# A change to a kernel

A Trainium2 kernel in Tile. Each change is traced through the code before it is run; then its result is given, and at the end why.

## The inputs

From the reference program:

~~~python
D_MODEL = 1024
BATCH = 1
SEQ = 256
DEPTH = 1
DEC_BATCH = 1
DEC_SEQ = 1024
PAST_LEN = 512
GRID_W = 64
MIX_WIDTH = D_MODEL
H_A = 4
DK_A = MIX_WIDTH // 8
DV_A = MIX_WIDTH // 8
H_B = 4
D_HEAD_B = MIX_WIDTH // 16
D_FF = ((8 * D_MODEL // 3 + 127) // 128) * 128
HGRN_CHUNK = 32
Q_BLOCK = 128
ROPE_THETA = 10000.0
N_MOD = 9
EPS = 1e-6
kernel_name = "hymba_hgrn2_diffattn_macaron_dit_step"
_drawn_inputs = setup_inputs
def setup_inputs(seed: int = 0) -> dict:
    key = jax.random.key(seed)
    ks = jax.random.split(key, 24)
    f32 = jnp.float32
    def nrm(k, shape, s=1.0):
        return s * jax.random.normal(k, shape, f32)
    mix_in = 3 * H_A * DK_A + 2 * H_A * DV_A + 3 * H_B * 2 * D_HEAD_B
    mix_out = H_A * DV_A + H_B * 2 * D_HEAD_B
    return {
        "x_prompt": nrm(ks[0], (BATCH, SEQ, D_MODEL)),
        "x_sample": nrm(ks[1], (DEC_BATCH, DEC_SEQ, D_MODEL)),
        "c": nrm(ks[2], (DEC_BATCH, D_MODEL)),
        "cache_attn_k": nrm(ks[3], (DEC_BATCH, DEPTH, PAST_LEN, H_B, 2, D_HEAD_B)),
        "cache_attn_v": nrm(ks[4], (DEC_BATCH, DEPTH, PAST_LEN, H_B, 2 * D_HEAD_B), 0.5),
        "state_hgrn": nrm(ks[5], (DEC_BATCH, DEPTH, 2, H_A, DK_A, DV_A), 0.5),
        "c_ctx": nrm(ks[6], (D_MODEL,)),
        "w_ada": nrm(ks[7], (DEPTH, D_MODEL, N_MOD * D_MODEL), 0.5 * D_MODEL ** -0.5),
        "b_ada": nrm(ks[8], (DEPTH, N_MOD * D_MODEL), 0.02),
        "norm_ffn1": 1.0 + nrm(ks[9], (DEPTH, D_MODEL), 0.05),
        "w_ffn1_in": nrm(ks[10], (DEPTH, D_MODEL, 2 * D_FF), D_MODEL ** -0.5),
        "w_ffn1_out": nrm(ks[11], (DEPTH, D_FF, D_MODEL), D_FF ** -0.5),
        "norm_mix": 1.0 + nrm(ks[12], (DEPTH, D_MODEL), 0.05),
        "w_mix_in": nrm(ks[13], (DEPTH, D_MODEL, mix_in), D_MODEL ** -0.5),
        "w_mix_out": nrm(ks[14], (DEPTH, mix_out, D_MODEL), mix_out ** -0.5),
        "hgrn_lb_logits": nrm(ks[15], (DEPTH + 1, H_A * DK_A), 0.5),
        "hgrn_out_norm": 1.0 + nrm(ks[16], (DEPTH, DV_A), 0.05),
        "attn_q_norm": 1.0 + nrm(ks[17], (DEPTH, D_HEAD_B), 0.05),
        "attn_k_norm": 1.0 + nrm(ks[18], (DEPTH, D_HEAD_B), 0.05),
        "attn_lambda": nrm(ks[19], (DEPTH, 4, D_HEAD_B), 0.1),
        "attn_subln": 1.0 + nrm(ks[20], (DEPTH, 2 * D_HEAD_B), 0.05),
        "norm_ffn2": 1.0 + nrm(ks[21], (DEPTH, D_MODEL), 0.05),
        "w_ffn2_in": nrm(ks[22], (DEPTH, D_MODEL, 2 * D_FF), D_MODEL ** -0.5),
        "w_ffn2_out": nrm(ks[23], (DEPTH, D_FF, D_MODEL), D_FF ** -0.5),
    }
def setup_inputs(seed=0):
    import zlib
    import numpy as np
    out = dict(_drawn_inputs(seed))
    spreads = {}
    factors = {'cache_attn_k': 5.979,
     'cache_attn_v': 4.99,
     'state_hgrn': 8.0,
     'norm_ffn1': 7.363,
     'hgrn_out_norm': 7.363,
     'attn_q_norm': 8.0,
     'attn_lambda': 8.0,
     'attn_subln': 5.978,
     'norm_ffn2': 7.132}
    for name, (base, spread) in spreads.items():
        noise = np.random.default_rng([zlib.crc32(name.encode()), seed]).standard_normal(out[name].shape)
        drawn = base * np.exp(spread * noise) if base else spread * noise
        out[name] = __import__('jax').numpy.asarray(drawn.astype(out[name].dtype))
    for name, factor in factors.items():
        out[name] = (out[name] * factor).astype(out[name].dtype)
    return out
~~~

## The kernel

This version passes the check below. Parts that the changes do not touch are left out, as marked.

~~~python
from collections import deque
from contextlib import ExitStack
import numpy as np
import concourse.bass as bass
import concourse.tile as tile
from concourse import mybir
F32 = mybir.dt.float32
F32R = mybir.dt.float32r
U8 = mybir.dt.uint8
AF = mybir.ActivationFunctionType
ALU = mybir.AluOpType
AX = mybir.AxisListType
PSUM = bass.MemoryType.PSUM
DRAM = bass.MemoryType.DRAM
P = 128
D = 1024
KD = D // P
NS, NP, NC = 1024, 256, 512
NT = NS + NP
TT = NT // P
FF = 2816
NF = FF // P
EPS = 1e-6
LAM_INIT = 0.2
CH = [(0, 512), (512, 512), (1024, 256)]
COND = [0, 0, 1]
FGROUPS = [(f, f + 1) for f in range(0, NF, 2)]
def sub(a, off, dims):
    return bass.AP(tensor=a.tensor, offset=a.offset + off,
                   ap=[list(a.ap[0])] + [list(d) for d in dims])
class Engine:
    def __init__(self, tc, eng):
        self.tc, self.eng, self.pinned = tc, eng, False
    def __getattr__(self, name):
        f = getattr(self.eng, name)
        def call(*a, **k):
            r = f(*a, **k)
            if self.pinned and r is not None:
                self.tc.keep_in_program_order(r)
            return r
        return call
class Engines:
    def __init__(self, tc):
        for n in ("tensor", "vector", "scalar", "gpsimd", "sync"):
            setattr(self, n, Engine(tc, getattr(tc.nc, n)))
    def pin(self, *names):
        for n in ("tensor", "vector", "scalar", "gpsimd", "sync"):
            getattr(self, n).pinned = n in names
class Kern:
    def __init__(self, tc, ins, outs):
        self.tc, self.nc, self.i, self.o = tc, Engines(tc), ins, outs
        self.wq, self.wready, self.side = deque(), deque(), []
        self.h, self.hgen = [None] * 3, [None] * 3
    def pool(self, name, space=None, side=None):
        kw = {} if space is None else {"space": space}
        if space != DRAM:
            kw["reuse_waits"] = "tile"
        if side is not None:
            kw["side"] = side
        return self.tc.tile_pool(name=name, bufs=1, **kw)
    def bank(self, name, cols=512, ps=None):
        pool, bufs = ps or self.ps
        t = pool.tile([P, 512], F32, tag="b", bufs=bufs, name=name)
        return t[:, :cols]
    def wload(self):
        nc = self.nc
        src, name = self.wq.popleft()
        shape = list(src.shape)
        raw = self.wp.tile(shape, F32, tag="wr", bufs=2, name=name + "r")
        nc.sync.dma_start(raw, src)
        hi = self.wp.tile(shape, F32R, tag="wh", bufs=4, name=name + "h")
        nc.scalar.copy(hi, raw)
        lo = self.wp.tile(shape, F32R, tag="wl", bufs=4, name=name + "l")
        nc.gpsimd.tensor_tensor(lo, raw, hi.bitcast(F32), op=ALU.subtract)
        self.wready.append((hi, lo))
    def ahead(self, n):
        while len(self.wready) < n and self.wq:
            self.wload()
    def wpop(self):
        self.ahead(1)
        return self.wready.popleft()
    def wcols(self, w, k0, nk, col, m, name):
        self.wq.append((w[0, k0 * P:(k0 + nk) * P, col:col + m].rearrange("(k p) m -> p k m", p=P), name))
    def tick(self):
        for g in list(self.side):
            if next(g, self) is self:
                self.side.remove(g)
    def finish(self, g):
        if g in self.side:
            for _ in g:
                pass
            self.side.remove(g)
    def finish_all(self):
        while self.side:
            self.tick()
    def mm3(self, out, pairs):
        nc = self.nc
        n = len(pairs)
        for j, (sh, sl, mh, ml) in enumerate(pairs):
            nc.tensor.matmul(out, sh, mh, start=j == 0, stop=False)
            nc.tensor.matmul(out, sh, ml, start=False, stop=False)
            nc.tensor.matmul(out, sl, mh, start=False, stop=j == n - 1)
    def setup(self, cp, tp):
        nc, i = self.nc, self.i
        cc = tp.tile([16, P], F32, tag="cc", bufs=1, name="cc")
        nc.scalar.dma_start(cc[0:8, :], i["c"].rearrange("o (r c) -> (o r) c", c=P))
        nc.scalar.dma_start(cc[8:16, :], i["c_ctx"].rearrange("(r c) -> r c", c=P))
        self.ident = cp.tile([P, P], F32, name="ident")
        nc.sync.dma_start(self.ident, i["c_ident"])
        self.ones = cp.tile([P, P], F32, name="ones")
        nc.gpsimd.memset(self.ones, 1.0)
        self.nh = cp.tile([P, 8], F32, name="nh")
        nc.gpsimd.memset(self.nh, -0.5)
        vec = tp.tile([104, P], F32, tag="vec", bufs=1, name="vec")
# ... lines 115 to 118 left out
        cs = tp.tile([16, P], F32, tag="cs", bufs=1, name="cs")
# ... lines 120 to 122 left out
        self.cst = cp.tile([P, KD, 2, 16], F32, name="cst")
# ... lines 124 to 127 left out
        self.vt = cp.tile([P, 104], F32, name="vt")
        nc.vector.tensor_copy(self.vt, pv)
        dl = cp.tile([P, 4], F32, name="dl")
        nc.vector.tensor_tensor(dl, self.vt[:, 96:100], self.vt[:, 100:104], op=ALU.subtract)
        tau = cp.tile([P, 4], F32, name="tau")
        nc.scalar.activation(tau, dl, AF.Tanh, scale=0.5)
        self.c0 = cp.tile([P, 4], F32, name="c0")
        nc.vector.tensor_scalar(self.c0, tau, 0.25, 0.75, op0=ALU.mult, op1=ALU.add)
        self.c1 = cp.tile([P, 4], F32, name="c1")
        nc.vector.tensor_scalar(self.c1, tau, -0.25, 0.25, op0=ALU.mult, op1=ALU.add)
        self.c1n = cp.tile([P, 4], F32, name="c1n")
        nc.vector.tensor_scalar(self.c1n, tau, 0.25, -0.25, op0=ALU.mult, op1=ALU.add)
        self.mt = [cp.tile([P, KD, 2], F32, name=f"mt{j}") for j in range(9)]
        self.sv = {}
        self.cp = cp
    def ada(self, tp, j, bufs):
        nc, i = self.nc, self.i
        ws = []
        def load(k):
            w = tp.tile([P, D], F32, tag="wada", bufs=bufs, name=f"wada{j}_{k}")
            nc.sync.dma_start(w, i["w_ada"][0, k * P:(k + 1) * P, j * D:(j + 1) * D])
            ws.append(w)
# ... lines 150 to 160 left out
        m = tp.tile([P, 256], F32, tag="wada", bufs=bufs, name=f"mada{j}")
# ... lines 162 to 169 left out
        if j in (1, 4, 7):
            s = self.cp.tile([P, KD, 2], F32, name=f"sv{j}")
# ... lines 172 to 176 left out
    def ada_block(self, tp, hp, b):
        nc, i = self.nc, self.i
        if b == 2:
            w = [hp.tile([P, KD, 256], F32, tag=t, name=f"wadb{t}") for t in ("hh2", "hl2")]
        else:
            w = hp.tile([P, 2, KD, 256], F32, tag=("hl1", "hh1")[b % 2], name=f"wadb{b}")
# ... lines 183 to 195 left out
        m = tp.tile([P, P], F32, tag="mada", bufs=2, name=f"madb{b}")
# ... lines 197 to 202 left out
        if b == 0:
            self.sv[0] = self.cp.tile([P, KD, 2], F32, name="sv1")
# ... lines 205 to 207 left out
    def load_x(self, c, rows):
        o, n = CH[c]
        self.rows[c] = rows
        for t, r in enumerate(rows):
            src = self.i["x_sample"][0][o + t * P:o + (t + 1) * P, :] if c < 2 else \
                self.i["x_prompt"][0][t * P:(t + 1) * P, :]
            self.nc.sync.dma_start(r, src)
    def x_sq(self, tp, c):
        ms = self.ms[c] = self.cp.tile([P, 2, 4], F32, name=f"ms{c}")
        for t, r in enumerate(self.rows[c]):
            for h in range(2):
                sq = tp.tile([P, 512], F32, tag="t", bufs=7, name=f"sqin{c}_{t}_{h}")
                self.nc.scalar.activation(sq, r[:, h * 512:(h + 1) * 512], AF.Square, accum_out=ms[:, h, t:t + 1])
    def x_T(self, xp, c):
        nc = self.nc
        n = CH[c][1]
        xt = self.x[c] = xp.tile([P, KD, n], F32, tag=f"x{c}", name=f"x{c}")
        for d in range(KD):
            b = self.bank(f"xt{c}_{d}", n)
            for t, r in enumerate(self.rows[c]):
                nc.tensor.transpose(b[:, t * P:(t + 1) * P], r[:, d * P:(d + 1) * P], self.ident)
            if d % 2 or c == 1:
                nc.vector.tensor_copy(xt[:, d], b)
            else:
                nc.scalar.copy(xt[:, d], b)
    def sumsq(self, tp, c, d):
        nc = self.nc
        n = CH[c][1]
        h = d // 4
        if d % 4 == 0:
            acc = tp.tile([P, n], F32, tag="t", bufs=7, name=f"sacc{c}_{h}")
            nc.scalar.activation(acc, self.x[c][:, d], AF.Square)
            self.acc[c] = [acc] if h == 0 else self.acc[c] + [acc]
        else:
            sq = tp.tile([P, n], F32, tag="t", bufs=7, name=f"sq{c}_{d}")
            nc.scalar.activation(sq, self.x[c][:, d], AF.Square)
            (nc.vector if h else nc.gpsimd).tensor_tensor(self.acc[c][h], self.acc[c][h], sq, op=ALU.add)
    def norm(self, tp, hp, c, which, ms=None, spill=None, step=4, lag=2):
# ... lines 246 to 259 left out
        m = tp.tile([P, 4], F32, tag="nm", bufs=2, name=f"nm{which}_{c}")
        nc.vector.tensor_scalar(m[:, :nt], ms[:, :nt], 1.0 / D, EPS, op0=ALU.mult, op1=ALU.add)
        r = tp.tile([P, 4], F32, tag="nr", bufs=2, name=f"nr{which}_{c}")
        nc.gpsimd.tensor_tensor(r[:, :nt], m[:, :nt], self.nh[:, :nt], op=ALU.pow)
        dg = tp.tile([P, nt, P], F32, tag="t", bufs=7, name=f"ndg{which}_{c}")
# ... lines 265 to 269 left out
        rb = self.bank(f"rb{which}_{c}", n)
        nc.tensor.matmul(rb, self.ones, dg.rearrange("p a b -> p (a b)"), start=True, stop=True)
        hi = hp.tile([P, KD, n], F32R, tag=f"hh{c}", name=f"hh{which}_{c}")
        lo = hp.tile([P, KD, n], F32R, tag=f"hl{c}", name=f"hl{which}_{c}")
        self.h[c] = hi, lo
        if not which:
            yield
        s, sh = self.sv[which], self.mt[3 * which]
        cd = COND[c]
        for d in range(KD):
            t = tp.tile([P, n], F32, tag="t", bufs=7, name=f"nt{which}_{c}_{d}")
            nc.vector.tensor_tensor(t, self.x[c][:, d], rb, op=ALU.mult)
            nc.scalar.activation(t, t, AF.Identity, scale=s[:, d, cd:cd + 1], bias=sh[:, d, cd:cd + 1])
            if d % 2:
                nc.vector.tensor_copy(hi[:, d], t)
                nc.vector.tensor_tensor(lo[:, d], t, hi[:, d].bitcast(F32), op=ALU.subtract)
            else:
                nc.scalar.copy(hi[:, d], t)
                nc.gpsimd.tensor_tensor(lo[:, d], t, hi[:, d].bitcast(F32), op=ALU.subtract)
            if d % step == step - 1 and d < KD - 1:
                yield
        if spill is not None:
            nc.sync.dma_start(spill[c], self.x[c])
    def start_norm(self, c, g):
        self.hgen[c] = g
        self.side.append(g)
    def need(self, c):
        if self.hgen[c] is not None:
            self.finish(self.hgen[c])
            self.hgen[c] = None
        return self.h[c]
    def ffn_units(self, win, wout, name):
        for fs in FGROUPS:
            for f in fs:
                self.wcols(win, 0, KD, f * P, P, f"{name}g{f}")
                self.wcols(win, 0, KD, FF + f * P, P, f"{name}u{f}")
            for f in fs:
                self.wq.append((wout[0, f * P:(f + 1) * P, :], f"{name}o{f}"))
    def ffn(self, tp, gp, g, name, done):
        nc = self.nc
        gt = {}
        def part_in(f, c, wg, wu):
# ... lines 312 to 315 left out
            s = tp.tile([P, n], F32, tag="t", bufs=7, name=f"{name}s{f}_{c}")
# ... lines 317 to 320 left out
            v = tp.tile([P, n], F32, tag="t", bufs=7, name=f"{name}v{f}_{c}")
            nc.vector.tensor_tensor(v, s, pu, op=ALU.mult)
            gh = gp.tile([P, n], F32R, tag=f"gh{f % 2}_{c}", name=f"{name}gh{f}_{c}")
            nc.scalar.copy(gh, v)
            gl = gp.tile([P, n], F32R, tag=f"gl{f % 2}_{c}", name=f"{name}gl{f}_{c}")
# ... lines 326 to 328 left out
        def part_out(fs, c, wo, last):
            n = CH[c][1]
            for d in range(KD):
                po = self.bank(f"{name}po{fs[0]}_{c}_{d}", n)
                ds = slice(d * P, (d + 1) * P)
                self.mm3(po, [(w[0][:, ds], w[1][:, ds], gt[f, c][0], gt[f, c][1]) for f, w in zip(fs, wo)])
                xx = self.x[c][:, d]
                nc.vector.scalar_tensor_tensor(xx, po, g[:, d, COND[c]:COND[c] + 1], xx, op0=ALU.mult, op1=ALU.add)
                if last:
                    done(c, d)
                if d % (2 if last else 4) == 1:
                    self.tick()
        for fs in FGROUPS[:-1]:
# ... lines 342 to 348 left out
            for c in range(3):
                part_out(fs, c, wo, False)
                if c == 0:
                    self.ahead(2)
# ... lines 353 to 361 left out
        wo = [self.wpop() for f in fs]
        part_out(fs, 0, wo, True)
        for c in range(1, 3):
            part_in(fs[1], c, wg, wu)
        self.ahead(2)
        for c in range(1, 3):
            part_out(fs, c, wo, True)
    def scratch(self, dp):
        self.v_d = dp.tile([P, TT, 512], F32, name="v_d")
        self.gs_d = dp.tile([P, TT, 512], F32, name="gs_d")
        self.va_d = dp.tile([P, TT, 512], F32, name="va_d")
        self.q_d = [dp.tile([P, 4, NT], F32, name=f"q_d{j}") for j in range(2)]
        self.k_d = [dp.tile([P, 4, 512 + NT], F32, name=f"k_d{j}") for j in range(2)]
        self.mo_d = [dp.tile([P, KD, NT], F32, name=f"mo_d{j}") for j in range(2)]
    def mix_consts(self, mp):
        nc, i = self.nc, self.i
        mf = self.apj.tile([P, 7, 64], F32, tag="qy", bufs=3, name="mf")
        nc.sync.dma_start(mf, i["c_mask"])
        self.mask0 = mp.tile([P, 64], F32, name="mask0")
        nc.vector.tensor_copy(self.mask0, mf[:, 0])
        self.mask = mp.tile([P, 6, 64], U8, name="mask")
        nc.vector.tensor_copy(self.mask, mf[:, 1:7])
        self.gam = mp.tile([P, P], F32, name="gam")
        nc.sync.dma_start(self.gam, i["hgrn_out_norm"][0].partition_broadcast(P))
        self.qg = mp.tile([P, 64], F32, name="qg")
        nc.sync.dma_start(self.qg, i["attn_q_norm"][0].partition_broadcast(P))
        nc.vector.tensor_scalar(self.qg, self.qg, -0.125, None, op0=ALU.mult)
        self.kg = mp.tile([P, 64], F32, name="kg")
        nc.sync.dma_start(self.kg, i["attn_k_norm"][0].partition_broadcast(P))
    def load_rope(self, mp, isk):
        self.rope = mp.tile([P, 2, 8, 64], F32, tag="rope", bufs=1, name=f"rope{isk}")
        self.nc.sync.dma_start(self.rope, self.i["c_rope"])
        r3 = self.rope.rearrange("p a t e -> p (a t) e")
        self.nc.gpsimd.tensor_tensor(r3, r3, sub(self.kg if isk else self.qg, 0, [(0, 16), (1, 64)]), op=ALU.mult)
    def tok_units(self, col, name):
        for kh in range(2):
            self.wcols(self.i["w_mix_in"], 4 * kh, 4, col, 256, f"{name}w{kh}")
    def proj_tok(self, name, emit):
        w = [self.wpop(), self.wpop()]
        for pr in range(TT // 2):
            for _ in self.proj_pair(w, name, emit, pr):
                self.tick()
            if pr == 0:
                self.ahead(2)
    def proj_pair(self, w, name, emit, pr):
        b = self.bank(f"{name}b{pr}")
        for j in range(2):
            t = 2 * pr + j
            hh, hl = self.need(t // 4)
            sl = slice(t % 4 * P, (t % 4 + 1) * P)
            self.mm3(b[:, j * 256:(j + 1) * 256],
                     [(hh[:, k, sl], hl[:, k, sl], w[k // 4][0][:, k % 4], w[k // 4][1][:, k % 4])
# ... lines 414 to 420 left out
    def proj_T(self, name, emit):
        w = self.wpop()
        for c, (o, n) in enumerate(CH):
            hh, hl = self.need(c)
            b = self.bank(f"{name}b{c}", n)
            self.mm3(b, [(w[0][:, k], w[1][:, k], hh[:, k], hl[:, k]) for k in range(KD)])
            emit(c, o, n, b)
            self.tick()
            if c == 0:
                self.ahead(3)
    def proj_v(self, ap, hp):
        nc = self.nc
        def emit(pr, b):
            st = ap.tile([P, 2, 256], F32, tag="s2", bufs=3, name=f"hv{hp}_{pr}")
            nc.scalar.copy(st.rearrange("p a b -> p (a b)"), b)
            nc.sync.dma_start(self.v_d[:, 2 * pr:2 * pr + 2, hp * 256:(hp + 1) * 256], st)
        self.proj_tok(f"hi{hp}", emit)
    def proj_g(self, ap, hp):
        nc = self.nc
        def emit(pr, b):
            st = ap.tile([P, 2, 256], F32, tag="s2", bufs=3, name=f"hg{hp}_{pr}")
            f = st.rearrange("p a b -> p (a b)")
            nc.scalar.activation(f, b, AF.Silu)
            nc.gpsimd.tensor_tensor(f.rearrange("p (a b) -> p a b", a=4), f.rearrange("p (a b) -> p a b", a=4),
                                    sub(self.gam, 0, [(0, 4), (1, P)]), op=ALU.mult)
            nc.sync.dma_start(self.gs_d[:, 2 * pr:2 * pr + 2, hp * 256:(hp + 1) * 256], st)
        self.proj_tok(f"hg{hp}", emit)
    def proj_av(self, ap, g):
        nc = self.nc
        def emit(pr, b):
            st = ap.tile([P, 2, 256], F32, tag="s2", bufs=3, name=f"av{g}_{pr}")
            nc.scalar.copy(st.rearrange("p a b -> p (a b)"), b)
            nc.sync.dma_start(self.va_d[:, 2 * pr:2 * pr + 2, g * 256:(g + 1) * 256], st)
            if pr == 4:
                nc.sync.dma_start(self.o["new_attn_v"][0, 0].rearrange("(t p) h e -> p t (h e)", p=P)
                                  [:, :, g * 256:(g + 1) * 256], st)
        return f"av{g}", emit
    def qk_T(self, ap, y, dst, g, col, name):
        nc = self.nc
# ... lines 460 to 464 left out
        hi = ap.tile([P, 512], F32R, tag="hl", bufs=4, name=name + "hi")
        nc.scalar.copy(hi, b)
        lo = ap.tile([P, 512], F32R, tag="hl", bufs=4, name=name + "lo")
        nc.vector.tensor_tensor(lo, b, hi.bitcast(F32), op=ALU.subtract)
        for s, d in ((hi, dst[0]), (lo, dst[1])):
            nc.sync.dma_start(d[:, 2 * g:2 * g + 2, col:col + 256], s.bitcast(F32).rearrange("p (a b) -> p a b", a=2))
    def proj_qk(self, ap, g, isk):
# ... lines 472 to 474 left out
        def emit(pr, b):
            n = f"{nm}{g}_{pr}"
            b3 = b.rearrange("p (a b) -> p a b", a=8)
            sq = ap.tile([P, 512], F32, tag="s2", bufs=3, name=n + "sq")
            nc.scalar.activation(sq, b, AF.Square)
            m = ap.tile([P, 8], F32, tag="qm", bufs=2, name=n + "m")
            nc.vector.reduce_sum(m, sq.rearrange("p (a b) -> p a b", a=8), axis=AX.X)
            nc.vector.tensor_scalar(m, m, 1.0 / 64, EPS, op0=ALU.mult, op1=ALU.add)
            r = ap.tile([P, 8], F32, tag="qr", bufs=2, name=n + "r")
            nc.gpsimd.tensor_tensor(r, m, self.nh, op=ALU.pow)
            yield
            y = ap.tile([P, 512], F32, tag="qy", bufs=3, name=n + "y")
# ... lines 487 to 494 left out
            if pr < 4:
                t2 = ap.tile([P, 512], F32, tag="s2", bufs=3, name=n + "t")
# ... lines 497 to 507 left out
            if isk:
                self.qk_T(ap, y, self.k_d, g, 512 + 256 * pr, n)
            else:
                self.qk_T(ap, y, self.q_d, g, 256 * pr, n)
        return f"{nm}{g}", emit
    def cache_k(self, ap):
        nc = self.nc
        src = self.i["cache_attn_k"][0, 0].rearrange("(t p) h m e -> p t (h m e)", p=P)
        for g in range(2):
            for pr in range(2):
                y = ap.tile([P, 512], F32, tag="qy", bufs=3, name=f"ck{g}_{pr}")
                nc.sync.dma_start(y.rearrange("p (a b) -> p a b", a=2),
                                  src[:, 2 * pr:2 * pr + 2, g * 256:(g + 1) * 256])
                yield
                self.qk_T(ap, y, self.k_d, g, 256 * pr, f"ck{g}_{pr}")
    def hgrn_units(self, hd):
        for col, nm in ((hd * P, "wq"), (1024 + hd * P, "wf"), (1536 + hd * P, "wb")):
            self.wcols(self.i["w_mix_in"], 0, KD, col, P, f"h{hd}{nm}")
    def hgrn_q(self, gp, hd):
        q = gp.tile([P, NT], F32, tag="I", bufs=2, name=f"h{hd}q")
        self.proj_T(f"h{hd}wq", lambda c, o, n, b: self.nc.scalar.copy(q[:, o:o + n], b))
        return q
    def hgrn_in(self, ap, gp, hd, q):
        nc = self.nc
        n_ = f"h{hd}"
        A = gp.tile([P, 2, NT], F32, tag="A", name=n_ + "A")
        B = gp.tile([P, 2, NT], F32, tag="B", name=n_ + "B")
        pr = gp.tile([P, 2, NT], F32, tag="P1", name=n_ + "P1")
        def e_f(dr):
            def e(c, o, n, b):
                t = ap.tile([P, n], F32, tag="s2", bufs=3, name=f"{n_}t{dr}_{c}")
                nc.scalar.activation(t, b, AF.Tanh, scale=0.5)
                nc.vector.tensor_scalar(pr[:, dr, o:o + n], t, self.c1[:, hd:hd + 1], self.c0[:, hd:hd + 1],
                                        op0=ALU.mult, op1=ALU.add)
                nc.gpsimd.tensor_scalar(A[:, dr, o:o + n], t, self.c1n[:, hd:hd + 1], self.c1[:, hd:hd + 1],
                                        op0=ALU.mult, op1=ALU.add)
                nc.vector.tensor_tensor(B[:, 1 - dr, o:o + n], q[:, o:o + n], pr[:, dr, o:o + n], op=ALU.mult)
            return e
        self.proj_T(n_ + "wf", e_f(0))
        self.proj_T(n_ + "wb", e_f(1))
        return A, B, q, pr
    def hgrn(self, ap, gp, hd, arrs):
        nc = self.nc
        A, B, q, pr = arrs
        n_ = f"h{hd}"
        groups = [(0, 4), (4, 8), (8, 10)]
        sc = gp.tile([P, TT, P], F32, tag="sc", name=n_ + "sc")
        s64 = gp.tile([P, TT, 64], F32, tag="v", name=n_ + "s64")
        I = gp.tile([P, NT], F32, tag="I", bufs=2, name=n_ + "I0")
# ... lines 557 to 559 left out
        def interleave(s):
            I = gp.tile([P, NT], F32, tag="I", bufs=2, name=f"{n_}I{s}")
            nc.scalar.copy(I.rearrange("p (c r j) -> p c r j", r=2, j=s),
                           sub(A, 0, [(2 * s, NT // (2 * s)), (NT + s, 2), (1, s)]))
            return I
        def pairs(I, lv, move):
            banks = []
            for a, e in ((0, 8), (8, 10)):
                b = self.bank(f"{n_}s{lv}_{a}", (e - a) * 64)
                for t in range(a, e):
                    for h in range(2):
                        nc.tensor.matmul(b[64 * h:64 * h + 64, (t - a) * 64:(t - a + 1) * 64],
                                         I[:, t * P + 64 * h:t * P + 64 * h + 64], move(t * P, h), start=True, stop=True,
                                         tile_position=(0, 64 * h))
                banks.append((a, e, b.rearrange("p (a b) -> p a b", b=64)))
            return banks
        for a, e, b in pairs(I, "d", lambda o, h: q[:, o + 64 * h:o + 64 * h + 64]):
            nc.vector.tensor_tensor(s64[:, a:e], b, sub(self.mask0, 0, [(0, e - a), (1, 64)]), op=ALU.mult)
        I = interleave(1)
        st = ap.tile([P, 2, P], F32, tag="st", bufs=1, name=n_ + "st")
# ... lines 580 to 582 left out
        for lv in range(7):
            nb = NT // s
            C = nb // 2
# ... lines 586 to 591 left out
            if lv < 6:
                I = interleave(2 * s)
# ... lines 594 to 596 left out
            for a, e, b in banks:
                if lv < 6:
                    nc.vector.copy_predicated(s64[:, a:e], self.mask[:, lv].unsqueeze(1).to_broadcast([P, e - a, 64]), b)
                else:
                    for h in range(2):
                        r = slice(64 * h, 64 * h + 64)
                        nc.scalar.copy(sc[r, a:e, 64 - 64 * h:128 - 64 * h], b[r])
            if lv == 6:
                for h in range(2):
                    r = slice(64 * h, 64 * h + 64)
                    nc.scalar.copy(sc[r, :, 64 * h:64 * h + 64], s64[r])
            p2 = gp.tile([P, nb], F32, tag="P2" if lv % 2 == 0 else "P1", name=f"{n_}P{2 * s}")
# ... lines 609 to 613 left out
        v = gp.tile([P, TT, P], F32, tag="v", name=n_ + "v")
        nc.sync.dma_start(v, self.v_d[:, :, hd * P:(hd + 1) * P])
        yield
        S = gp.tile([P, 2, TT, P], F32, tag="P1", name=n_ + "S")
        fin = ap.tile([P, 2, P], F32, tag="fin", bufs=1, name=n_ + "fin")
        def kt_of(dr, a, e):
            b = self.bank(f"{n_}kt{dr}_{a}", (e - a) * P)
            for t in range(a, e):
                nc.tensor.transpose(b[:, (t - a) * P:(t - a + 1) * P], A[:, dr, t * P:(t + 1) * P], self.ident)
            kt = ap.tile([P, 4, P], F32, tag="hl", bufs=4, name=f"{n_}kt{dr}{a}")
            nc.scalar.copy(kt[:, :e - a].rearrange("p a b -> p (a b)"), b)
            return kt
        def chain(dr, a, e, kt):
            u = self.bank(f"{n_}u{dr}_{a}", (e - a) * P)
            ts = list(range(a, e))[::1 if dr == 0 else -1]
            for t in ts:
                nc.tensor.matmul(u[:, (t - a) * P:(t - a + 1) * P], kt[:, t - a], v[:, t], start=True, stop=True)
            for t in ts:
                ut = u[:, (t - a) * P:(t - a + 1) * P]
# ... lines 633 to 638 left out
                else:
                    src = st[:, dr] if (dr, t) in ((0, 0), (1, 7)) else S[:, dr, t]
                    nc.vector.scalar_tensor_tensor(dst, src, pr[:, dr * TT + t:dr * TT + t + 1], ut,
                                                   op0=ALU.mult, op1=ALU.add)
        order = [((0, 0, 4), (1, 4, 8)), ((0, 4, 8), (1, 0, 4)), ((0, 8, 10), (1, 8, 10))]
        kts = [kt_of(*x) for x in order[0]]
        yield
        for j, pair in enumerate(order):
            for x, kt in zip(pair, kts):
                chain(*x, kt)
            if j < 2:
                kts = [kt_of(*x) for x in order[j + 1]]
            yield
        for dr in range(2):
            nc.sync.dma_start(self.o["new_state"][0, 0, dr, hd], fin[:, dr])
        prev = None
        for a, e in groups:
            w = (e - a) * P
            gs = ap.tile([P, 4, P], F32, tag="s2", bufs=3, name=f"{n_}gs{a}")[:, :e - a]
            nc.sync.dma_start(gs, self.gs_d[:, a:e, hd * P:(hd + 1) * P])
            b = self.bank(f"{n_}o{a}", w)
            for t in range(a, e):
                o = b[:, (t - a) * P:(t - a + 1) * P]
                ops = [(sc[:, t], v[:, t])]
                if t != 8:
                    ops.append((B[:, 1, t * P:(t + 1) * P], st[:, 0] if t == 0 else S[:, 0, t]))
                if t != 9:
                    ops.append((B[:, 0, t * P:(t + 1) * P], st[:, 1] if t == 7 else S[:, 1, t]))
                for j, (l, r) in enumerate(ops):
                    nc.tensor.matmul(o, l, r, start=j == 0, stop=j == len(ops) - 1)
            b3 = b.rearrange("p (a b) -> p a b", b=P)
            y = ap.tile([P, 4, P], F32, tag="s2", bufs=3, name=f"{n_}y{a}")[:, :e - a]
            nc.scalar.activation(y, b3, AF.Square)
            m = ap.tile([P, 4], F32, tag="hm", bufs=2, name=f"{n_}m{a}")[:, :e - a]
            nc.vector.reduce_sum(m, y, axis=AX.X)
            nc.vector.tensor_scalar(m, m, 1.0 / P, EPS, op0=ALU.mult, op1=ALU.add)
            r = ap.tile([P, 4], F32, tag="hr", bufs=2, name=f"{n_}r{a}")[:, :e - a]
            nc.gpsimd.tensor_tensor(r, m, self.nh[:, :e - a], op=ALU.pow)
            nc.vector.tensor_tensor(y, b3, sub(r, 0, [(1, e - a), (0, P)]), op=ALU.mult)
            nc.gpsimd.tensor_tensor(y, y, gs, op=ALU.mult)
            yield
            if prev is not None:
                self.mo_T(ap, *prev)
            prev = (y, hd, a, e, f"{n_}mo{a}")
            yield
        yield
        yield
        self.mo_T(ap, *prev)
    def mo_T(self, ap, y, kt, a, e, name, ps=None):
        nc = self.nc
        w = (e - a) * P
        b = self.bank(name, w, ps)
        for t in range(e - a):
            nc.tensor.transpose(b[:, t * P:(t + 1) * P], y[:, t], self.ident)
        hi = ap.tile([P, 512], F32R, tag="hl", bufs=4, name=name + "hi")[:, :w]
        nc.scalar.copy(hi, b)
        lo = ap.tile([P, 512], F32R, tag="hl", bufs=4, name=name + "lo")[:, :w]
        nc.vector.tensor_tensor(lo, b, hi.bitcast(F32), op=ALU.subtract)
        nc.sync.dma_start(self.mo_d[0][:, kt, a * P:e * P], hi.bitcast(F32))
        nc.sync.dma_start(self.mo_d[1][:, kt, a * P:e * P], lo.bitcast(F32))
    def att_consts(self, cp, tp):
        nc, i = self.nc, self.i
        self.sg = cp.tile([P, P], F32, name="sg")
        nc.sync.dma_start(self.sg, i["attn_subln"][0].partition_broadcast(P))
        nc.vector.tensor_scalar(self.sg, self.sg, 1.0 - LAM_INIT, None, op0=ALU.mult)
        l4 = tp.tile([P, 4, 64], F32, tag="l4", name="l4")
        nc.sync.dma_start(l4.rearrange("p a b -> p (a b)"),
                          i["attn_lambda"][0].rearrange("a b -> (a b)").partition_broadcast(P))
        lp = tp.tile([P, 2, 64], F32, tag="lp", name="lp")
        nc.vector.tensor_tensor(lp, l4[:, 0:4:2], l4[:, 1:4:2], op=ALU.mult)
        ls = tp.tile([P, 2], F32, tag="ls", name="ls")
        nc.vector.reduce_sum(ls, lp, axis=AX.X)
        nc.scalar.activation(ls, ls, AF.Exp)
        self.nlam = cp.tile([P, 1], F32, name="nlam")
        nc.vector.tensor_tensor(self.nlam, ls[:, 1:2], ls[:, 0:1], op=ALU.subtract)
        nc.vector.tensor_scalar(self.nlam, self.nlam, -LAM_INIT, None, op0=ALU.add)
    def att_load(self, hp, hd):
        nc = self.nc
        n_ = f"a{hd}"
        NK = 512 + NT
        z = hd % 2
        qq = hp.tile([P, 2, NT], F32R, tag=f"hh{z}", name=f"{n_}q")
        kk = hp.tile([P, 2, NK], F32R, tag=f"hl{z}", name=f"{n_}k")
        kl = hp.tile([P, NK], F32R, tag=("hh2", "hl2")[z], name=f"{n_}kl")
        qs, k1 = [qq[:, 0], qq[:, 1]], [kk[:, 0], kk[:, 1]]
        for m in range(2):
            a = slice(64 * m, 64 * m + 64)
            for r in range(2):
                nc.sync.dma_start(qs[m][64 * r:64 * r + 64].bitcast(F32), self.q_d[(m + r) % 2][a, hd])
                nc.sync.dma_start(k1[m][64 * r:64 * r + 64].bitcast(F32), self.k_d[0][a, hd])
            if m == 0:
                nc.sync.dma_start(kl.bitcast(F32), self.k_d[1][:, hd])
        return qs, k1, kl
    def att_load_v(self, kp, hd):
        nc = self.nc
        v = kp.tile([P, 14, P], F32, tag="av", bufs=2, name=f"a{hd}v")
        nc.sync.dma_start(v[:, 0:4], self.i["cache_attn_v"][0, 0].rearrange("(t p) h e -> p t h e", p=P)[:, :, hd])
        nc.sync.dma_start(v[:, 4:14], self.va_d[:, :, hd * P:(hd + 1) * P])
        return v,
    def attention(self, hp, ap, tp, psS, first, at_last, rest):
        loaded = {0: first}
        pipe, tails = deque(), []
        def step():
            for g in list(tails):
                if next(g, self) is self:
                    tails.remove(g)
        def tail(args):
            g = self.att_tail(tp, *args)
            next(g)
            tails.append(g)
        def acc(hd, a):
            return (tp.tile([P, 4, P], F32, tag="o4", bufs=3, name=f"a{hd}o4{a}"),
                    tp.tile([P, 4], F32, tag="s0", bufs=3, name=f"a{hd}s0{a}"),
                    tp.tile([P, 4], F32, tag="q0", bufs=3, name=f"a{hd}q0{a}"))
        def back():
            blk, t, args = pipe.popleft()
            next(blk)
            if t in (3, 7):
                tail(args)
        small = None
        for hd in range(4):
            for t in range(8):
                if t == 2:
                    if hd < 3:
                        loaded[hd + 1] = self.att_load(hp, hd + 1) + self.att_load_v(ap, hd + 1)
                    else:
                        at_last()
                    small_acc = acc(hd, 8)
                    small = self.att_prompt(ap, psS, hd, loaded[hd], *small_acc)
                if t % 4 == 0:
                    full_acc = acc(hd, t)
                blk = self.att_block(ap, psS, hd, t, loaded[hd], *full_acc)
                old = pipe[0][0] if len(pipe) == 2 else None
                next(blk)
                if old:
                    next(old)
                    next(old)
                elif rest:
                    next(rest.pop(0))
                next(blk)
                next(blk)
                if old:
                    next(old)
                elif rest:
                    next(rest.pop(0))
                next(blk)
                if pipe:
                    next(pipe[-1][0])
                if old:
                    back()
                if small is not None and next(small, self) is self:
                    small = None
                    tail((hd, 8, 10) + small_acc)
                step()
                pipe.append((blk, t, (hd, t // 4 * 4, t + 1) + full_acc))
        next(pipe[-1][0])
        while pipe:
            for _ in range(3):
                next(pipe[0][0])
            back()
        return tails
    def att_sq(self, ap, o, q, name):
        j = ap.tile([P, P], F32, tag="osq", bufs=2, name=name + "osq")
        self.nc.scalar.activation(j, o, AF.Square, accum_out=q)
    def att_prompt(self, ap, psS, hd, loaded, o2, s0, q0):
        nc = self.nc
        qs, k1, kl, v = loaded
        n_ = f"a{hd}p"
        S = psS.tile([P, 1536], F32, tag="S", bufs=2, name=f"{n_}S")
        ks = slice(1536, 1792)
        for m in range(2):
            r = slice(64 * m, 64 * m + 64)
            for j in range(2):
                out = S[:, (2 * m + j) * 256:(2 * m + j + 1) * 256]
                t = slice((8 + j) * P, (9 + j) * P)
                nc.tensor.matmul(out, qs[m][:, t], k1[m][:, ks], start=True, stop=False)
                nc.tensor.matmul(out, qs[m][r, t], kl[r, ks], start=False, stop=True)
        mx = ap.tile([P, 4], F32, tag="pmx", bufs=1, name=f"{n_}mx")
        nc.vector.tensor_reduce(mx, S[:, 0:1024].rearrange("p (a b) -> p a b", a=4), axis=AX.X, op=ALU.min)
        p = ap.tile([P, 4, 256], F32, tag="pp", bufs=1, name=f"{n_}p")
        s1 = ap.tile([P, 2], F32, tag="ps1", bufs=1, name=f"{n_}s1")
        for m in range(2):
            for j in range(2):
                n = 2 * m + j
                nc.scalar.activation(p[:, n], S[:, n * 256:(n + 1) * 256], AF.Exp, bias=mx[:, n:n + 1], scale=-1.0,
                                     accum_out=(s1 if m else s0)[:, j:j + 1])
        yield
        r1 = ap.tile([P, 2], F32, tag="pr1", bufs=1, name=f"{n_}r1")
        nc.vector.reciprocal(r1, s1)
        cf = ap.tile([P, 2], F32, tag="pcf", bufs=1, name=f"{n_}cf")
        nc.vector.scalar_tensor_tensor(cf, s0[:, 0:2], self.nlam, r1, op0=ALU.mult, op1=ALU.mult)
        for j in range(2):
            nc.vector.scalar_tensor_tensor(p[:, j], p[:, 2 + j], cf[:, j:j + 1], p[:, j], op0=ALU.mult, op1=ALU.add)
        yield
        b = self.bank(f"{n_}T", 512, self.psb)
        for n in range(4):
            nc.tensor.transpose(b[:, n * P:(n + 1) * P], p[:, n // 2, n % 2 * P:(n % 2 + 1) * P], self.ident)
        aT = ap.tile([P, 4, P], F32, tag="paT", bufs=1, name=f"{n_}aT")
        nc.scalar.copy(aT.rearrange("p a b -> p (a b)"), b)
        yield
        o = self.bank(f"{n_}o", 2 * P, self.psb)
        for j in range(2):
            for n in range(2):
                nc.tensor.matmul(o[:, j * P:(j + 1) * P], aT[:, 2 * j + n], v[:, 12 + n], start=n == 0, stop=n == 1)
        nc.vector.tensor_copy(o2[:, 0:2].rearrange("p a b -> p (a b)"), o)
        for j in range(2):
            self.att_sq(ap, o2[:, j], q0[:, j:j + 1], f"{n_}{j}")
    def att_tail(self, ap, hd, a, e, o4, s0, q0):
        nc = self.nc
        n_ = f"a{hd}"
        ne = e - a
        o4, s0, q0 = o4[:, :ne], s0[:, :ne], q0[:, :ne]
        y = ap.tile([P, 4, P], F32, tag="ay", bufs=2, name=f"{n_}y{a}")[:, :ne]
        m = ap.tile([P, 4], F32, tag="am", bufs=2, name=f"{n_}m{a}")[:, :ne]
        r0 = ap.tile([P, 4], F32, tag="ar0", bufs=2, name=f"{n_}r0{a}")[:, :ne]
        nc.vector.reciprocal(r0, s0)
        nc.gpsimd.tensor_tensor(m, q0, r0, op=ALU.mult)
        nc.gpsimd.tensor_tensor(m, m, r0, op=ALU.mult)
        nc.gpsimd.tensor_scalar(m, m, 1.0 / P, EPS, op0=ALU.mult, op1=ALU.add)
        r = ap.tile([P, 4], F32, tag="ar", bufs=2, name=f"{n_}r{a}")[:, :ne]
        nc.gpsimd.tensor_tensor(r, m, self.nh[:, :ne], op=ALU.pow)
        nc.gpsimd.tensor_tensor(r, r, r0, op=ALU.mult)
        nc.gpsimd.tensor_tensor(y, o4, sub(r, 0, [(1, ne), (0, P)]), op=ALU.mult)
        nc.gpsimd.tensor_tensor(y, y, sub(self.sg, 0, [(0, ne), (1, P)]), op=ALU.mult)
        yield
        yield
        yield
        self.mo_T(ap, y, 4 + hd, a, e, f"{n_}mo{a}", self.psb)
    def att_block(self, ap, psS, hd, t, loaded, o4, s0, q0):
        nc = self.nc
        qs, k1, kl, v = loaded
        n_ = f"a{hd}_{t}"
        sl = t % 4
        nk, kc = 1536, 512
        nt = nk // P
        ps, ss, Ss = [], [], []
        def scores(m):
            S = psS.tile([P, 1536], F32, tag="S", bufs=2, name=f"{n_}S{m}")
            for c in range(nk // kc):
                out = S[:, c * kc:(c + 1) * kc]
                ks = slice(c * kc, (c + 1) * kc)
                r = slice(64 * m, 64 * m + 64)
                nc.tensor.matmul(out, qs[m][:, t * P:(t + 1) * P], k1[m][:, ks], start=True, stop=False)
                nc.tensor.matmul(out, qs[m][r, t * P:(t + 1) * P], kl[r, ks], start=False, stop=True)
            Ss.append(S)
        def soft(m):
            S = Ss[m]
            mx = ap.tile([P, 1], F32, tag="mx", bufs=4, name=f"{n_}mx{m}")
            nc.vector.tensor_reduce(mx, S[:, :nk], axis=AX.X, op=ALU.min)
            p = ap.tile([P, 1536], F32, tag=f"p{m}", bufs=3 - m, name=f"{n_}p{m}")[:, :nk]
            s = s0[:, sl:sl + 1] if m == 0 else ap.tile([P, 1], F32, tag="s1", bufs=2, name=f"{n_}s1")
            nc.scalar.activation(p, S[:, :nk], AF.Exp, bias=mx, scale=-1.0, accum_out=s)
            ps.append(p)
            ss.append(s)
        scores(0)
        yield
        soft(0)
        yield
        scores(1)
        yield
        soft(1)
        yield
        r1 = ap.tile([P, 1], F32, tag="r1", bufs=2, name=f"{n_}r1")
        nc.vector.reciprocal(r1, ss[1])
        cf = ap.tile([P, 1], F32, tag="cf", bufs=2, name=f"{n_}cf")
        nc.vector.scalar_tensor_tensor(cf, ss[0], self.nlam, r1, op0=ALU.mult, op1=ALU.mult)
        nc.vector.scalar_tensor_tensor(ps[0], ps[1], cf, ps[0], op0=ALU.mult, op1=ALU.add)
        yield
        aT = ap.tile([P, 12, P], F32, tag="aT", bufs=1, name=f"{n_}aT")
        for j in range(0, 12, 4):
            w = min(4, nt - j)
            if w > 0:
                b = self.bank(f"{n_}T{j}", w * P, self.psb)
                for q in range(w):
                    nc.tensor.transpose(b[:, q * P:(q + 1) * P], ps[0][:, (j + q) * P:(j + q + 1) * P], self.ident)
                nc.scalar.copy(aT[:, j:j + w].rearrange("p a b -> p (a b)"), b)
            yield
        o = self.bank(f"{n_}o", P, self.psb)
        for j in range(nt):
            nc.tensor.matmul(o, aT[:, j], v[:, j], start=j == 0, stop=j == nt - 1)
        nc.vector.tensor_copy(o4[:, sl], o)
        self.att_sq(ap, o4[:, sl], q0[:, sl:sl + 1], n_)
        yield
    def load_mo(self, hp, c, a, e):
        nc = self.nc
        o, n = CH[c]
        if c not in self.mo:
            self.mo[c] = [hp.tile([P, KD, n], F32R, tag=f"{tg}{c}", name=f"mo{tg}{c}") for tg in ("hh", "hl")]
        for j in range(2):
            nc.sync.dma_start(self.mo[c][j][:, a:e].bitcast(F32), self.mo_d[j][:, a:e, o:o + n])
    def load_x2(self, xp, c):
        self.x[c] = xp.tile([P, KD, CH[c][1]], F32, tag=f"x{c}", name=f"xr{c}")
        for d in range(0, KD, 4):
            self.nc.sync.dma_start(self.x[c][:, d:d + 4], self.xd[c][:, d:d + 4])
            yield
    def loads(self, hp, xp):
        for c in range(1, 3):
            for k in range(0, KD, 2):
                self.load_mo(hp, c, k, k + 2)
                if k % 4:
                    yield
            yield from self.load_x2(xp, c)
    def mix_out(self, c, ds, done):
        nc = self.nc
        n = CH[c][1]
        mo = self.mo[c]
        for d in ds:
            w = self.wpop()
            b = self.bank(f"mob{c}_{d}", n)
            self.mm3(b, [(w[0][:, k], w[1][:, k], mo[0][:, k], mo[1][:, k]) for k in range(KD)])
            xx = self.x[c][:, d]
            nc.vector.scalar_tensor_tensor(xx, b, self.mt[5][:, d, COND[c]:COND[c] + 1], xx,
                                           op0=ALU.mult, op1=ALU.add)
            done(c, d)
            self.ahead(3)
            self.tick()
    def out_y(self, tp, c, hf):
        nc = self.nc
        o, n = CH[c]
        dst = self.o["y_sample"][0] if c < 2 else self.o["y_prompt"][0]
        o = o if c < 2 else 0
        yield
        for t in range(n // P):
            r = tp.tile([P, 512], F32, tag="t", bufs=7, name=f"yo{c}_{t}_{hf}")
            b = self.bank(f"yb{c}_{t}_{hf}")
            for q in range(4):
                nc.tensor.transpose(b[:, q * P:(q + 1) * P], self.x[c][:, hf * 4 + q, t * P:(t + 1) * P], self.ident)
            if t % 2:
# ... lines 967 to 972 left out
def build(tc, ins, outs):
    K = Kern(tc, ins, outs)
# ... lines 975 to 977 left out
    MIX = [["g0", "k0"], ["v1", "k1"], ["g1", "q0"], ["q1", "a0", "a1"]]
    COL = {"v": 512, "g": 2048, "q": 2560, "k": 3072, "a": 3584}
    K.tok_units(512, "hi0")
    for hd in range(4):
# ... lines 982 to 988 left out
    with ExitStack() as top:
        cp = top.enter_context(K.pool("cp"))
        K.wp = top.enter_context(K.pool("wp"))
        dp = top.enter_context(K.pool("dp", DRAM))
        K.scratch(dp)
        K.xd = [dp.tile([P, KD, n], F32, name=f"xd{c}") for c, (o, n) in enumerate(CH)]
# ... lines 995 to 997 left out
        with K.pool("xx", side="right") as xp, K.pool("t1", side="right") as t1:
            with K.pool("t0", side="right") as t0:
                K.setup(cp, t0)
                blocks = [K.ada_block(t0, hp, b) for b in range(4)]
                K.load_x(0, [t0.tile([P, D], F32, tag="xin", bufs=4, name=f"xin0_{t}") for t in range(4)])
# ... lines 1003 to 1009 left out
                for b in range(4):
# ... lines 1011 to 1014 left out
                    elif b == 1:
                        K.ahead(2)
                        rows = [hp.tile([P, 2, D], F32, tag=t, name="x1" + t) for t in ("hh2", "hl2")]
                        K.load_x(1, [r[:, j] for r in rows for j in range(2)])
                    next(norm, None)
            with K.pool("g", side="right") as gp, K.pool("t2", side="right") as t2:
                K.load_x(2, [t2.tile([P, D], F32, tag="wada", bufs=2, name=f"xin2_{t}") for t in range(2)])
# ... lines 1022 to 1043 left out
                def done1(c, d):
                    K.sumsq(t1, c, d)
                    if d == KD - 1:
                        K.start_norm(c, K.norm(t1, hp, c, 1, spill=K.xd, lag=(1,4,2)[c]))
# ... lines 1048 to 1059 left out
        for hd in range(4):
# ... lines 1061 to 1066 left out
            for w in MIX[hd]:
                g = int(w[1])
                if w == "g0":
                    K.load_rope(mp, True)
                elif w == "g1":
                    K.load_rope(mp, False)
                if w[0] == "v":
                    K.proj_v(ap, g)
                elif w[0] == "g":
                    K.proj_g(ap, g)
                elif w[0] == "k":
                    K.proj_tok(*K.proj_qk(ap, g, True))
                elif w[0] == "q":
                    K.proj_tok(*K.proj_qk(ap, g, False))
                elif w == "a0":
                    avs = [[K.wpop(), K.wpop(), *K.proj_av(ap, g)] for g in range(2)]
                    def av(g, prs):
                        for pr in prs:
                            for _ in K.proj_pair(avs[g][:2], *avs[g][2:], pr):
                                K.tick()
# ... lines 1087 to 1107 left out
            def done2(c, d):
                K.sumsq(t1, c, d)
                if d == KD - 1:
                    K.start_norm(c, K.norm(t1, hp, c, 2, lag=(2, 2, 1)[c]))
# ... lines 1112 to 1124 left out
                    def done3(c, d):
                        if d % 4 == 3:
                            K.side.append(K.out_y(t1, c, d // 4))
                    K.ffn(t1, gp, K.mt[8], "f2", done3)
                    K.finish_all()
def constants():
# ... lines 1131 to 1137 left out
    inv = np.power(np.float32(10000.0), -np.arange(0, 32, 2, dtype=np.float32) / np.float32(32)).astype(np.float32)
    tok = np.arange(NS)
    row = (tok // 64).astype(np.float32)[:, None] * inv
    col = (tok % 64).astype(np.float32)[:, None] * inv
    cos = np.concatenate([np.cos(row)] * 2 + [np.cos(col)] * 2, axis=1)
    sin = np.concatenate([np.sin(row), -np.sin(row), np.sin(col), -np.sin(col)], axis=1)
    rope = np.stack([cos, sin]).astype(np.float32).reshape(2, 8, P, 64).transpose(2, 0, 1, 3)
    return {"c_ident": np.eye(P, dtype=np.float32), "c_mask": mask, "c_rope": np.ascontiguousarray(rope)}
_INS = ["x_prompt", "x_sample", "c", "cache_attn_k", "cache_attn_v", "state_hgrn", "c_ctx", "w_ada", "b_ada",
        "norm_ffn1", "w_ffn1_in", "w_ffn1_out", "norm_mix", "w_mix_in", "w_mix_out", "hgrn_lb_logits",
        "hgrn_out_norm", "attn_q_norm", "attn_k_norm", "attn_lambda", "attn_subln", "norm_ffn2",
        "w_ffn2_in", "w_ffn2_out"]
_OUTS = {"y_prompt": (1, NP, D), "y_sample": (1, NS, D), "new_attn_k": (1, 1, NP, 4, 2, 64),
         "new_attn_v": (1, 1, NP, 4, P), "new_state": (1, 1, 2, 4, P, P)}
def kernel(**inputs):
    import concourse.bacc as bacc
    from concourse.bass_utils import run_bass_kernel_spmd
    nc = bacc.Bacc("TRN2", target_bir_lowering=False, num_devices=1)
    arrays = {k: np.ascontiguousarray(inputs[k]) for k in _INS}
    arrays.update(constants())
    ins = {k: nc.dram_tensor(k, a.shape, mybir.dt.from_np(a.dtype), kind="ExternalInput").ap()
           for k, a in arrays.items()}
    outs = {k: nc.dram_tensor(k, s, F32, kind="ExternalOutput").ap() for k, s in _OUTS.items()}
    with tile.TileContext(nc) as tc:
        build(tc, ins, outs)
    r = run_bass_kernel_spmd(nc, [arrays], core_ids=[0])
    return tuple(r.results[0][k] for k in _OUTS)
~~~

## The check

Each version is built for the chip and then run in the instruction-level simulator with its race detector on. The run must end, and the outputs must be finite and agree with the reference within bounds. A version can fail by a data race, a semaphore race, a deadlock, NaN or inf, wrong values, a read of memory that it has not written, or a refusal by the build. The simulator fills memory that was never written with NaN and refuses most reads of bytes that still belong to an earlier tile. Tile gives a tile its slot at its first write; tiles of one tag take their slots in the order in which the code first writes them, while other ready work may be reordered; a deadlock over slots is found when the kernel is built.

## Change 1, to the kernel above

~~~diff
--- before.py
+++ after.py
@@ -720,15 +720,18 @@
         qq = hp.tile([P, 2, NT], F32R, tag=f"hh{z}", name=f"{n_}q")
         kk = hp.tile([P, 2, NK], F32R, tag=f"hl{z}", name=f"{n_}k")
         kl = hp.tile([P, NK], F32R, tag=("hh2", "hl2")[z], name=f"{n_}kl")
+        qe = self.wp.tile([P, NS], F32R, tag="wl", bufs=4, name=f"{n_}qe")
         qs, k1 = [qq[:, 0], qq[:, 1]], [kk[:, 0], kk[:, 1]]
         for m in range(2):
             a = slice(64 * m, 64 * m + 64)
             for r in range(2):
                 nc.sync.dma_start(qs[m][64 * r:64 * r + 64].bitcast(F32), self.q_d[(m + r) % 2][a, hd])
                 nc.sync.dma_start(k1[m][64 * r:64 * r + 64].bitcast(F32), self.k_d[0][a, hd])
-            if m == 0:
-                nc.sync.dma_start(kl.bitcast(F32), self.k_d[1][:, hd])
-        return qs, k1, kl
+                nc.sync.dma_start(kl[64 * r:64 * r + 64, m * 768:(m + 1) * 768].bitcast(F32),
+                                  self.k_d[1][a, hd, r * 768:(r + 1) * 768])
+            nc.sync.dma_start(qe[64 - 64 * m:128 - 64 * m].bitcast(F32), self.q_d[0][a, hd, 0:NS])
+        nc.sync.dma_start(kl[:, 1536:NK].bitcast(F32), self.k_d[1][:, hd, 1536:NK])
+        return qs, k1, kl, qe
     def att_load_v(self, kp, hd):
         nc = self.nc
         v = kp.tile([P, 14, P], F32, tag="av", bufs=2, name=f"a{hd}v")
@@ -802,7 +805,7 @@
         self.nc.scalar.activation(j, o, AF.Square, accum_out=q)
     def att_prompt(self, ap, psS, hd, loaded, o2, s0, q0):
         nc = self.nc
-        qs, k1, kl, v = loaded
+        qs, k1, kl, _, v = loaded
         n_ = f"a{hd}p"
         S = psS.tile([P, 1536], F32, tag="S", bufs=2, name=f"{n_}S")
         ks = slice(1536, 1792)
@@ -866,20 +869,21 @@
         self.mo_T(ap, y, 4 + hd, a, e, f"{n_}mo{a}", self.psb)
     def att_block(self, ap, psS, hd, t, loaded, o4, s0, q0):
         nc = self.nc
-        qs, k1, kl, v = loaded
+        qs, k1, kl, qe, v = loaded
         n_ = f"a{hd}_{t}"
         sl = t % 4
-        nk, kc = 1536, 512
+        nk = 1536
         nt = nk // P
         ps, ss, Ss = [], [], []
         def scores(m):
             S = psS.tile([P, 1536], F32, tag="S", bufs=2, name=f"{n_}S{m}")
-            for c in range(nk // kc):
-                out = S[:, c * kc:(c + 1) * kc]
-                ks = slice(c * kc, (c + 1) * kc)
-                r = slice(64 * m, 64 * m + 64)
-                nc.tensor.matmul(out, qs[m][:, t * P:(t + 1) * P], k1[m][:, ks], start=True, stop=False)
-                nc.tensor.matmul(out, qs[m][r, t * P:(t + 1) * P], kl[r, ks], start=False, stop=True)
+            q = slice(t * P, (t + 1) * P)
+            for c in range(0, nk, 512):
+                nc.tensor.matmul(S[:, c:c + 512], qs[m][:, q], k1[m][:, c:c + 512], start=True, stop=False)
+            for r, c, n in ((0, 0, 512), (1, 768, 256), (1, 1024, 512), (0, 512, 256)):
+                rs = slice(64 * r, 64 * r + 64)
+                o = m * 768 + c - 768 * r
+                nc.tensor.matmul(S[:, c:c + n], (qs[m] if r == m else qe)[rs, q], kl[rs, o:o + n], start=False, stop=True)
             Ss.append(S)
         def soft(m):
             S = Ss[m]
~~~

### Trace

1. The hunks, in order.
- `att_load`: adds `qe`, [128, 1024] F32R, in pool `wp`, tag "wl", `bufs=4`. Replaces the single `kl` DMA with four [64, 768] DMAs and one [128, 256] DMA. Adds two DMAs into `qe` from `q_d[0]`. Returns four values.
- `att_prompt`: unpacks five values and ignores `qe`.
- `att_block`: unpacks five values and drops `kc`. `scores` issues three `start=True` matmuls, then four 64-row matmuls into the PSUM tile `S` (tag "S", [128, 1536] fp32, three banks).

2. Are the tuples consistent? `att_load` gives 4 values and `att_load_v` gives 1, so `loaded[hd + 1]` has 5, matching both unpackings. The construction of `first` is in left-out lines of `build`. The diff does not alter it.

3. Space and slots of `qe`. It takes 1024 × 4 = 4096 bytes per partition. A `wl` tile for `wcols(win, 0, KD, f * P, P, ...)` is [128, 8, 128], also 4096 bytes, so the tag does not grow. At most two `qe` tiles are read in the same period (head hd, and hd+1 from `t == 2`), out of four slots. How many weight tiles sit in `wready` during attention depends on `at_last` and left-out lines. The printed code shows no slot cycle.

4. Who writes `qe` before the first read? m=0: `qe[64:128]` ← `q_d[0][0:64, hd, 0:1024]`. m=1: `qe[0:64]` ← `q_d[0][64:128, hd, 0:1024]`. All 128 partitions and 1024 columns are written. Reads use `q = slice(t * P, (t + 1) * P)` with t up to 7, ending at column 1024, inside the tile.

5. New layout of `kl` (NK = 512 + 1280 = 1792):
- m=0, r=0: rows 0:64, cols 0:768 ← map 0, keys 0:768.
- m=0, r=1: rows 64:128, cols 0:768 ← map 0, keys 768:1536.
- m=1, r=0: rows 0:64, cols 768:1536 ← map 1, keys 0:768.
- m=1, r=1: rows 64:128, cols 768:1536 ← map 1, keys 768:1536.
- Cols 1536:1792, all rows ← the old layout.
Every byte is written once. `att_prompt` reads `kl[r, ks]` with `ks = slice(1536, 1792)`, which holds what it held before.

6. Is the stationary operand always the hi part of q for map m? `qs[m]` rows 64r.. hold `q_d[(m + r) % 2][a]`. For r == m the index is 2m mod 2 = 0, the hi part: `qs[0][0:64]` and `qs[1][64:128]`. For r ≠ m: m=0, r=1 reads `qe[64:128]`, hi of map 0, and m=1, r=0 reads `qe[0:64]`, hi of map 1. Both operands use the same `rs`, so their start partitions agree (0 or 64). Both are F32R in SBUF.

7. Moving columns, `o = m * 768 + c - 768 * r`.
- m=0: (0,0,512) o=0, keys 0:512. (1,768,256) o=0, keys 768:1024. (1,1024,512) o=256, cols 256:768, keys 1024:1536. (0,512,256) o=512, keys 512:768.
- m=1: o = 768, 768, 1024, 1280. The last reads cols 1280:1536 of rows 0:64, keys 512:768 of map 1.
Each output range `S[:, c:c + n]` receives its own keys, and 0:1536 is covered once.

8. Banks and accumulation bits. Call the banks X (cols 0:512), Y (512:1024), Z (1024:1536). The seven matmuls of `scores(m)`:
- M1 X, M2 Y, M3 Z: 128 rows, `start=True`.
- M4: X, rows 0:64.
- M5: Y cols 768:1024, rows 64:128.
- M6: Z, rows 64:128.
- M7: Y cols 512:768, rows 0:64.
No output crosses a bank. The Trainium skill, "PSUM — Partial Sum Buffer", states that a first matmul clears the bits of its own bank only, and that the last-matmul flag has no hardware effect. M1 to M3 each clear one bank and set all its columns, and M4 to M7 add. Y gets `stop=True` twice, on M5 and M7. The arithmetic equals the old sum.

9. Can two row tiles write one bank together? In the old code each bank got a 128-row matmul and then a single 64-row matmul, followed by a 128-row matmul. Now Y is written by M5 from row tile 64 and by M7 from row tile 0. The same PSUM page states that different row tiles must not access one bank at the same time, that software has to synchronise them, and that disjoint columns do not avoid a collision. Both write all 128 partitions of Y, so all four quadrants are shared.

10. What stands between M5 and M7? Both are TensorE instructions on one tile `S`. Tile gives two TensorE writes to a bank queue order only, and that is not enough across row tiles. The code adds no wait. The one separator is M6, on rows 64:128 like M5. The Trainium skill, "TensorE: Matmul & The Clock Gate", states that matmuls start and end in program order, and that those on different row groups run concurrently with starts a few nanoseconds apart. M7 therefore starts after M6 starts and may overlap it, which is harmless alone, since M6 writes Z. M6 shares array rows with M5 and streams after it, which narrows the overlap. But the same page describes the drain of one matmul overlapping the fill of the next, so M5 can still be writing Y when M6 starts. Program order of starts does not place the end of M5 before the start of M7. No printed line closes this.

11. Remaining pairs. M4 (X, tile 0) runs beside M5 (Y) and M6 (Z), on different banks. M2 and M5 share Y, with a full 128-row matmul first and a 64-row one after it, so they are not row tiles of one tiling mode. After M7 the next matmul writes another live tile, or a reused "S" slot released after `soft` has read it. `soft(m)` reads `S[:, :nk]` under Tile's dependency on all seven writers.

12. Occurrence. The pair M5/M7 is issued in every `scores(m)`, first at hd=0, t=0, m=0, last at hd=3, t=7, m=1, 64 times in all.

13. Weighing. Indices, coverage and values check out, and space does not grow. The second `stop=True` on Y and the `wl` slot pressure rest on unseen behaviour and carry no verdict. The fault shown by the printed lines is two writes into bank Y from different row tiles with nothing but queue order and one intervening matmul between them, present on every schedule. Whether M6 counts as sufficient separation leaves real doubt. The forecast is a PSUM bank conflict reported at the first `scores(0)`.

Verdict before the run: it fails with a data race (chance of passing: 40 in 100).

### Result

The version failed with a data race.

~~~text
PsumBankConflict: PSUM bank conflict (core 0): PE WRITE(a0_0S0_13689) and the earlier PE WRITE(a0_0S0_13689) both use PSUM bank 3, partitions 0-31, and nothing orders them: the earlier instruction is PE instruction #9451 and engine PE is only synchronized with PE instructions through #9433. PSUM collision: two Tensor Engine matmuls from different row tiles (stationary operands at SBUF partitions 64 and 0, tiling mode 64x128) write the same PSUM bank quadrant (partitions 0-127 and 0-127) without ordering. The PE array runs different row tiles of one tiling mode concurrently; on trn2 this is NRT error 1004 (PSUM_COLLISION) at 4 or more fp32 columns per matmul and silently wrong sums at 1-2 columns.
Prior Instruction I-13694 :  PE Matmult wait:S[DMAHW3_49]>=704 out=[dt.float32@a0_0S0_13689_set+768:[[1536, 128], [1, 256]]] in=[dt.float32r@a0kl_13546_set+114688:[[1792, 64], [1, 256]], dt.float32r@a0qe_13547_set+65536:[[1024, 64], [1, 128]]] start_tensor_calc=False stop_tensor_calc=True tile_size=(64, 128) tile_position=(64, 0) 
Current Instruction I-13696 :  PE Matmult out=[dt.float32@a0_0S0_13689_set+512:[[1536, 128], [1, 256]]] in=[dt.float32r@a0kl_13546_set+512:[[1792, 64], [1, 256]], dt.float32r@a0q_13544_set:[[2560, 64], [1, 128]]] start_tensor_calc=False stop_tensor_calc=True tile_size=(64, 128) tile_position=(0, 0)  update:S[PE_49]+=7
~~~

## Trying a fix

Steps 9 and 10 found it: #9451 (I-13694) is M5, `S[:, 768:1024]` from rows 64; I-13696 is M7, `S[:, 512:768]` from rows 0. Each bank needs one row tile, so the split of `kl` must follow 512-column banks, in loads and `scores` alike.

~~~diff
--- before.py
+++ after.py
@@ -728,6 +728,9 @@
                 nc.sync.dma_start(qs[m][64 * r:64 * r + 64].bitcast(F32), self.q_d[(m + r) % 2][a, hd])
                 nc.sync.dma_start(k1[m][64 * r:64 * r + 64].bitcast(F32), self.k_d[0][a, hd])
-                nc.sync.dma_start(kl[64 * r:64 * r + 64, m * 768:(m + 1) * 768].bitcast(F32),
-                                  self.k_d[1][a, hd, r * 768:(r + 1) * 768])
+                k0 = r * 512 * (1 + m)
+                kw = 512 if r == m else 1024
+                ko = k0 + 512 * (m - r)
+                nc.sync.dma_start(kl[64 * r:64 * r + 64, ko:ko + kw].bitcast(F32),
+                                  self.k_d[1][a, hd, k0:k0 + kw])
             nc.sync.dma_start(qe[64 - 64 * m:128 - 64 * m].bitcast(F32), self.q_d[0][a, hd, 0:NS])
         nc.sync.dma_start(kl[:, 1536:NK].bitcast(F32), self.k_d[1][:, hd, 1536:NK])
@@ -881,8 +884,9 @@
             for c in range(0, nk, 512):
                 nc.tensor.matmul(S[:, c:c + 512], qs[m][:, q], k1[m][:, c:c + 512], start=True, stop=False)
-            for r, c, n in ((0, 0, 512), (1, 768, 256), (1, 1024, 512), (0, 512, 256)):
+            for r, c in ((0, 0), (1, 1024), (1 - m, 512)):
                 rs = slice(64 * r, 64 * r + 64)
-                o = m * 768 + c - 768 * r
-                nc.tensor.matmul(S[:, c:c + n], (qs[m] if r == m else qe)[rs, q], kl[rs, o:o + n], start=False, stop=True)
+                o = c + 512 * (m - r)
+                nc.tensor.matmul(S[:, c:c + 512], (qs[m] if r == m else qe)[rs, q], kl[rs, o:o + 512],
+                                 start=False, stop=True)
             Ss.append(S)
         def soft(m):
~~~

Bank 512:1024 of `S` now belongs to rows 64:128 for m=0 and rows 0:64 for m=1, each `S` tile having one short matmul per bank. The pieces of `kl` fill 512 + 1024 columns in both row halves, so size and DMA count stay the same. The offsets give every key once. What remains is a fault later in attention that the early stop hid, likeliest over the `qe` slots in tag "wl"; the build already accepted those. Chance of passing: 88 in 100.

The patched version passed the check.

The run confirms that keeping the short matmuls of every bank of a `scores` tile to one row half passes the check; the patched version was not run on a chip. The patch cures the fault and adds no wait. "Each bank needs one row tile" is stricter than the rule: two row tiles may write one bank if the later write waits for the earlier one to complete. It keeps `qe` but gives up the even split: one row half takes 1024 keys, the other 512. "each `S` tile having one short matmul per bank" is false of `att_prompt`, which issues two per bank, safely from one row half.

## Why change 1 failed

The deciding rule comes from the Trainium skill, "PSUM — Partial Sum Buffer": different row tiles may not write one bank at once, and software must order them. Before the change, the short matmuls into any one bank of `S` all came from one row half, so no such pair arose.

On trn2 such an overlap raises error 1004 at four or more fp32 columns, and these matmuls write 256; whether the pair overlaps in time on a chip was not run.

The trace in hindsight. Steps 9 and 10 decided it, and the conflict came at the first `scores(0)`, as steps 12 and 13 said. The result settles the doubt of step 13: M6, which runs on M5's rows and writes another bank, does not count as ordering. The build accepted two `stop=True` matmuls on one bank, but the run stopped at M7, the second of them, so step 8 stays open. The patched version keeps `qe` under tag "wl" with `bufs=4` and passes, so the slot pressure of step 3 was no fault. Step 2 (how `first` is built) and step 3 (tiles held in `wready`) rested on left-out lines.

To carry over. When matmuls from different row tiles of one tiling mode write one PSUM tile, map each output column range to its 512-column fp32 bank and check that no bank, on shared 32-partition quadrants, is written from two such row tiles with only queue order between the writes. Disjoint columns do not order the two writes, and neither does a matmul in between that runs on the first writer's rows into another bank.
